# A change to a kernel

A Trainium2 kernel in Tile. Each change is traced through the code before it is run; then its result is given, and at the end why.

## The inputs

From the reference program:

~~~python
D_MODEL = 1024
BATCH = 1
SEQ = 512
DEPTH = 1
CHUNK = 64
EPS = 1e-6
D_MIX = D_MODEL
D_A = D_MIX // 2
A_HEADS = 4
A_HEAD_DIM = D_A // A_HEADS
GMLP_BLOCK = 128
D_B = D_MIX - D_A
B_HEADS = 4
B_KEY_DIM = D_B // B_HEADS
B_VAL_DIM = D_B // B_HEADS
D_BK = B_HEADS * B_KEY_DIM
D_BV = B_HEADS * B_VAL_DIM
D_IN = 2 * D_A + 2 * D_BK + 2 * D_BV
N_GROUPS = 4
EXPERTS_PER_GROUP = 8
N_EXPERTS = N_GROUPS * EXPERTS_PER_GROUP
TOP_K_IN_GROUP = 2
D_EXPERT = D_MODEL // 2
MOE_BLOCK = 256
DEPTH_2 = 2
N_MIXERS = 4
CONV_WIDTH = 3
CONV_DIM = D_MODEL
DIL_WINDOWS = (128, 512, 2048)
DIL_RATES = (1, 4, 16)
DIL_HEADS = 8
DIL_HEAD_DIM = D_MODEL // DIL_HEADS
DIL_DIM = DIL_HEADS * DIL_HEAD_DIM
SWA_HALF = 128
SWA_Q_HEADS = 16
SWA_KV_HEADS = 4
SWA_HEAD_DIM = 64
SWA_DIM = SWA_Q_HEADS * SWA_HEAD_DIM
DIFF_HEADS = 8
DIFF_HEAD_DIM = D_MODEL // (2 * DIFF_HEADS)
DIFF_DIM = DIFF_HEADS * 2 * DIFF_HEAD_DIM
Q_BLOCK = 128
ROPE_THETA = 10000.0
NORM_EPS = 1e-6
SUBLN_EPS = 1e-5
def setup_inputs(seed=0):
    out = dict(first_inputs(seed))
    for name, value in second_inputs(seed + 1).items():
        if name != "x":
            out[name + "_2"] = value
    return out
def setup_inputs(seed=0):
    import zlib
    import numpy as np
    out = dict(_drawn_inputs(seed))
    spreads = {}
    factors = {'gmlp_v_gain': 2.936,
     'hgrn_lower_bounds': 4.022,
     'b_group_router': 6.424,
     'b_expert_router': 3.454,
     'norm_g_2': 5.666,
     'final_g_2': 2.822}
    for name, (base, spread) in spreads.items():
        noise = np.random.default_rng([zlib.crc32(name.encode()), seed]).standard_normal(out[name].shape)
        drawn = base * np.exp(spread * noise) if base else spread * noise
        out[name] = __import__('jax').numpy.asarray(drawn.astype(out[name].dtype))
    for name, factor in factors.items():
        out[name] = (out[name] * factor).astype(out[name].dtype)
    return out
~~~

## The kernel

This version passes the check below. Parts that the changes do not touch are left out, as marked.

~~~python
from collections import deque
from functools import partial
from contextlib import ExitStack
import concourse.bass as bass
import concourse.tile as tile
from concourse import mybir
from concourse._compat import with_exitstack
F32 = mybir.dt.float32
F32R = mybir.dt.float32r
BF = mybir.dt.bfloat16
I32 = mybir.dt.int32
AF = mybir.ActivationFunctionType
OP = mybir.AluOpType
AX = mybir.AxisListType
PSUM = bass.MemoryType.PSUM
S, D = 512, 1024
KT = D // 128
NT = S // 128
NE, NG, EPG = 32, 4, 8
CAP = 64
NEXTRA = 8
NPAIR = NE // 2
HEADS = 8
EPS = 1e-6
BIG = 1.0e6
NEG = -1.0e30
SLOTS = 21
# ... lines 28 to 36 left out
):
    nc = tc.nc
    V, A, P, T = nc.vector, nc.scalar, nc.gpsimd, nc.tensor
    dbg = dbg or {}
    cp = ctx.enter_context(tc.tile_pool(name="const", bufs=1))
    wp = ctx.enter_context(tc.tile_pool(name="big", bufs=SLOTS))
    sp = ctx.enter_context(tc.tile_pool(name="small", bufs=2))
    pp = ctx.enter_context(tc.tile_pool(name="psum", bufs=8, space=PSUM))
    ctx.enter_context(tc.manual_schedule())
    live = [0]
    def W(shape, dt=F32, name="w"):
        live[0] += 1
        return wp.tile(shape, dt, tag="w", name=name)
    def free(*ts):
        live[0] -= len(ts)
    def bank(shape=(128, 512), name="ps"):
        return pp.tile(list(shape), F32, tag="b", name=name)
    def mm(o, l, r, start, stop):
        T.matmul(o, l, r, start=start, stop=stop)
    specs = []
    loaded, parts, wlive = {}, {}, [0]
    at = {"load": 0, "split": 0, "taken": 0, "reserve": 2, "ahead": 2, "depth": 2, "most": SLOTS}
    def want(src, shape, cut=True):
        specs.append((src, shape, cut))
        return len(specs) - 1
    def emit_load():
        j = at["load"]
        src, shape, _ = specs[j]
        loaded[j] = W(shape, name="ld")
        wlive[0] += 0 if specs[j][2] else 1
        nc.sync.dma_start(loaded[j], src)
        at["load"] = j + 1
    def emit_split(cuts=1):
        j = at["split"]
        while at["load"] <= j:
            emit_load()
        _, shape, cut = specs[j]
        at["split"] = j + 1
        if cut:
            raw = loaded.pop(j)
            hi = W(shape, F32R, name="hi")
            lo = W(shape, F32R, name="lo")
            parts[j] = (hi, lo)
            n = shape[1] // cuts
            for a in range(cuts):
                r = slice(a * n, (a + 1) * n)
                A.activation(hi[:, r], raw[:, r], AF.Copy)
                V.tensor_tensor(lo[:, r], raw[:, r], hi[:, r].bitcast(F32), op=OP.subtract)
                if a == cuts - 1:
                    free(raw)
                yield
    def pump():
        while (at["load"] < len(specs) and at["load"] - at["split"] < at["depth"]
               and live[0] < SLOTS - at["reserve"] and wlive[0] < at["most"]):
            emit_load()
    def presplit():
        j = at["split"]
        if j < at["load"] and j < at["taken"] + at["ahead"] and live[0] < SLOTS - 1 and specs[j][2]:
            for _ in emit_split():
                pass
    def get(j):
        while at["split"] <= j:
            for _ in emit_split():
                pass
        at["taken"] = j + 1
        return parts.pop(j) if specs[j][2] else loaded.pop(j)
    side, back = deque(), deque()
    def step(queue):
        while queue:
            try:
                next(queue[0])
                return
            except StopIteration:
                queue.popleft()
    def drain(queue=side):
        while queue:
            step(queue)
    def feat_spec(src, c0):
        return want(src[:, c0:c0 + 256].rearrange("(k p) f -> p k f", p=128), [128, 8, 256])
    def tok_spec(src, c0, order=(0, 1)):
        return [want(src[a * 512:(a + 1) * 512, c0:c0 + 512].rearrange("(k p) f -> p k f", p=128),
                     [128, 4, 512]) for a in order]
    xr = x[0].rearrange("(t p) d -> p t d", p=128)
    h = cp.tile([128, NT, D], F32, name="h")
# ... lines 121 to 129 left out
    for t in range(NT):
        nc.sync.dma_start(h[:, t, :], xr[:, t, :])
        if t == 0:
            nc.sync.dma_start(g1[:, 0, :], norm1_gain[0:1, :].to_broadcast([128, D]))
            emit_load()
    ident = cp.tile([128, 128], F32, name="ident")
    ones = cp.tile([128, 128], F32, name="ones")
    jp = cp.tile([128, 128], F32, name="jp")
    P.iota(jp, pattern=[[1, 128]], base=0, channel_multiplier=-1, allow_small_or_imprecise_dtypes=True)
    V.tensor_scalar(ident, jp, 0.0, None, op0=OP.is_equal)
    mhalf = cp.tile([128, 8], F32, name="mhalf")
    V.memset(mhalf, -0.5)
    def rstd(out, ss, n, eps, w):
        P.tensor_scalar(out, ss, 1.0 / n, eps, op0=OP.mult, op1=OP.add)
        P.tensor_tensor(out, out, mhalf[:, :w], op=OP.pow)
    class Split:
        def __init__(self):
            self.t = {}
        def quad(self, a):
            if a not in self.t:
                self.t[a] = [W([128, 4, 512], F32R, name=n) for n in ("ah", "al")]
            return self.t[a]
        def __getitem__(self, k):
            hi, lo = self.quad(k // 4)
            return hi[:, k % 4, :], lo[:, k % 4, :]
        def free(self):
            for t in self.t.values():
                free(*t)
    def sumsq(t, src, out, junk):
        if t % 4 == 2:
            V.scalar_tensor_tensor(junk[:, 1, :], src, 1.0, src, op0=OP.mult, op1=OP.mult, accum_out=out)
        else:
            A.activation(junk[:, 0, :], src, AF.Square, accum_out=out)
    def turn_split(dst, half, t, src):
        pt = bank()
        c = slice(t * 128, (t + 1) * 128)
        for k in range(4):
            T.transpose(pt[:, k * 128:(k + 1) * 128], src[:, k * 128:(k + 1) * 128], ident)
        p3 = pt.rearrange("p (k s) -> p k s", k=4)
        hi, lo = dst.quad(half)
        A.activation(hi[:, :, c], p3, AF.Copy)
        V.tensor_tensor(lo[:, :, c], p3, hi[:, :, c].bitcast(F32), op=OP.subtract)
    LB, NB2, BS, NGC, BM, CK, CC = 0, 8, 16, 20, 36, 84, 108
    NROW = 116
    rows = cp.tile([NROW, 128], F32, name="rows")
    cols = cp.tile([128, NROW], F32, name="cols")
    ph = ExitStack()
    hp_ = ph.enter_context(tc.tile_pool(name="phase1", bufs=1))
    smask = hp_.tile([128, 512], F32, name="smask")
    cm_f = hp_.tile([128, 128], F32, name="cm_f")
    cmask = hp_.tile([128, 128], I32, name="cmask")
    sv = hp_.tile([128, 4, 2, 4], F32, name="sv")
    so = hp_.tile([128, 4, 4, 2], F32, name="so")
    dec = hp_.tile([128, 4, 8], F32, name="dec")
    lbt = hp_.tile([128, 6, 4], F32, name="lbt")
    lb, oml = lbt[:, 0, :], lbt[:, 1, :]
    RUN = 6
    def run_group(ps, terms, first=True, last=True):
        terms = list(terms)
        for n, (l, r) in enumerate(terms):
            mm(ps, l, r, first and n == 0, last and n == len(terms) - 1)
            if n % RUN == RUN - 1:
                yield
    def passes(pairs):
        for lh, ll, rh, rl in pairs:
            yield lh, rh
            yield lh, rl
            yield ll, rh
    def feat_job(j, act, evac, m0):
        hi, lo = get(j)
        for m in range(2):
            ps = bank()
            c = slice(m * 128, (m + 1) * 128)
            yield from run_group(ps, passes(
                (hi[:, k, c], lo[:, k, c], *act[k]) for k in range(KT)))
            evac(m0 + m, ps)
        free(hi, lo)
    def half_pass(ps, w, act, t, a, first, last):
        c = slice(t * 128, (t + 1) * 128)
        return run_group(ps, passes(
            (act[4 * a + k][0][:, c], act[4 * a + k][1][:, c], w[0][:, k, :], w[1][:, k, :])
            for k in range(4)), first, last)
    def tok_job(js, act, evac, order=(0, 1)):
        ps = {}
        for n, a in enumerate(order):
            w = get(js[n])
            for t in range(NT):
                if n == 0:
                    ps[t] = bank()
                yield from half_pass(ps[t], w, act, t, a, n == 0, n == 1)
                if n == 1:
                    evac(t, ps[t])
            free(*w)
    def tile_job(js, act, evac, order=(0, 1)):
        wts = [get(j) for j in js]
        for t in range(NT):
            ps = bank()
            for n, a in enumerate(order):
                yield from half_pass(ps, wts[n], act, t, a, n == 0, n == 1)
            evac(t, ps)
        free(*[b for w in wts for b in w])
    def drive(gen, every=2, back_every=2):
        n = 0
        for _ in gen:
            n += 1
            pump()
            presplit()
            if n % every == 0:
                step(side)
            if n % back_every == 0:
                step(back)
    mods = {}
    def mod_task(l, eng):
        acc = W([128, 2, D], name="acc")
        m = cp.tile([128, 24], F32, name=f"mod{l}")
        wms = deque()
        todo = [(part, n) for part in range(3) for n in range(4)]
        def load(part, n):
            wm = W([128, 2, D], name="wm")
            eng.dma_start(wm, w_mod_2[l, n * 256:(n + 1) * 256, part * D:(part + 1) * D]
                          .rearrange("(k p) f -> p k f", p=128))
            wms.append(wm)
        load(*todo[0])
        for i, (part, n) in enumerate(todo):
            if i + 1 < len(todo):
                load(*todo[i + 1])
            yield
            wm = wms.popleft()
            dst = acc[:, part % 2, :]
            for k in range(2):
                s = cs[:, 2 * n + k:2 * n + k + 1]
                if n + k == 0:
                    V.tensor_scalar(dst, wm[:, k, :], s, None, op0=OP.mult)
                else:
                    V.scalar_tensor_tensor(dst, wm[:, k, :], s, dst, op0=OP.mult, op1=OP.add)
                yield
            free(wm)
            if n == 3:
                for _ in range(3):
                    yield
                pc = bank()
                for j in range(8):
                    mm(pc[:, j:j + 1], dst[:, j * 128:(j + 1) * 128], ones[:, 0:1], True, True)
                b = BM + 24 * l + 8 * part
                V.tensor_tensor(m[:, 8 * part:8 * part + 8], pc[:, :8], cols[:, b:b + 8], op=OP.add)
                yield
        V.scalar_tensor_tensor(m[:, 8:16], m[:, 8:16], 1.0, cols[:, NGC + 8 * l:NGC + 8 * l + 8],
# ... lines 277 to 280 left out
    def gate_rows(l, gb):
        for a in range(2):
            pt = bank()
            for k in range(4):
                T.transpose(pt[:, k * 128:(k + 1) * 128], mods[l][2][:, 4 * a + k:4 * a + k + 1].to_broadcast([128, 128]), ident)
            A.activation(gb[:, a * 512:(a + 1) * 512], pt, AF.Copy)
    cs = cp.tile([128, 8], F32, name="cs")
    xs = [W([128, 2, D], name="xs") for _ in range(2)]
    junk = W([128, 2, D], name="junk")
    ss1 = cp.tile([128, 8], F32, name="ss1")
    nT = Split()
    def norm1(t):
        x_t = xs[t // 2][:, t % 2, :]
        sumsq(t, h[:, t, :], ss1[:, t:t + 1], junk)
        rstd(ss1[:, 4 + t:5 + t], ss1[:, t:t + 1], D, EPS, 1)
        V.scalar_tensor_tensor(x_t, h[:, t, :], ss1[:, 4 + t:5 + t], g1[:, 0, :], op0=OP.mult, op1=OP.mult)
    def turn1(t):
        for half in range(2):
            turn_split(nT, half, t, xs[t // 2][:, t % 2, half * 512:(half + 1) * 512])
# ... lines 300 to 310 left out
    wsT = rowg[:, 3, :].rearrange("p (g j) -> p g j", g=4)
    nc.sync.dma_start(rowg[:, 0, :], gmlp_v_gain[0:1, :].to_broadcast([128, 512]))
    nc.sync.dma_start(rowg[:, 1, :], hgrn_out_gain[0:1, :].to_broadcast([128, 512]))
    nc.sync.dma_start(ws, gmlp_w_s[0].rearrange("g i j -> i g j"))
    pump()
    norm1(0)
    turn1(0)
# ... lines 318 to 332 left out
        pc = bank()
# ... lines 334 to 337 left out
        V.tensor_scalar(cm_f, jp, 0.0, None, op0=OP.is_ge)
# ... lines 339 to 358 left out
    IV = W([128, 4, 512], name="iv")
    def ev_i(t, ps):
        A.activation(IV[:, t, :], ps, AF.Copy)
# ... lines 362 to 364 left out
    HA, HB = {}, {}
    HO = W([128, 4, 512], name="ho")
    def ev_f(m, ps):
        F, K = HA[m // 2][:, m % 2, :], HA[m // 2][:, 2 + m % 2, :]
        A.activation(F, ps, AF.Sigmoid)
        V.tensor_scalar(F, F, oml[:, m:m + 1], lb[:, m:m + 1], op0=OP.mult, op1=OP.add)
        V.tensor_scalar(K, F, -1.0, 1.0, op0=OP.mult, op1=OP.add)
    def ev_q(m, ps):
        Q = HB[m // 2][:, m % 2, :]
        A.activation(Q, ps, AF.Sigmoid)
        V.tensor_tensor(Q, ps, Q, op=OP.mult)
    def ch(ap):
        return ap.rearrange("p (c s) -> p c s", s=64)
    hgrn_done = []
    def hgrn(a):
# ... lines 380 to 405 left out
        SC, KDT = ([hd[:, i + l, :] for l in range(2)] for i in (0, 2))
        ST = W([128, 2, 8, 128], name="st")
# ... lines 408 to 439 left out
        for l in range(2):
# ... lines 441 to 444 left out
            for n4 in range(4):
                c = slice(n4 * 128, (n4 + 1) * 128)
                if n4:
                    mm(po[:, c], SC[l][:, c], IV[:, n4, e], True, False)
                else:
                    for b in range(2):
                        mm(po[64 * b:64 * b + 64, c], SC[l][:, b * 64:(b + 1) * 64], IV[:, n4, e], True, b == 0)
                for n in range(max(2 * n4, 1), 2 * n4 + 2):
                    b = n % 2
                    mm(po[64 * b:64 * b + 64, c], B[l][:, n * 64:(n + 1) * 64], st[:, n, :], False, True)
            po3 = po.rearrange("p (t e) -> p t e", e=128)
            sq = sp.tile([128, 512], F32, name="sq", tag="sq")
            A.activation(sq, po, AF.Square)
            V.tensor_reduce(so[:, m, :, 0], sq.rearrange("p (t e) -> p t e", e=128), axis=AX.X, op=OP.add)
            rstd(so[:, m, :, 1], so[:, m, :, 0], 128, EPS, 4)
            V.tensor_tensor(HO[:, :, e], po3, so[:, m, :, 1:2].to_broadcast([128, 4, 128]), op=OP.mult)
            yield
        free(hb, hd, ST)
# ... lines 463 to 469 left out
    GV = W([128, 4, 512], name="gv")
    def ev_v(t, ps):
        gv = GV[:, t, :]
        A.activation(gv, ps, AF.Gelu)
        sq = sp.tile([128, 512], F32, name="sq", tag="sq")
        A.activation(sq, gv, AF.Square)
        V.tensor_reduce(sv[:, t, 0, :], sq.rearrange("p (g e) -> p g e", e=128), axis=AX.X, op=OP.add)
        rstd(sv[:, t, 1, :], sv[:, t, 0, :], 128, EPS, 4)
        g3 = gv.rearrange("p (g e) -> p g e", e=128)
        V.tensor_tensor(g3, g3, sv[:, t, 1, :, None].to_broadcast([128, 4, 128]), op=OP.mult)
        V.tensor_tensor(gv, gv, rowg[:, 0, :], op=OP.mult)
    drive(tok_job(j_v, nT, ev_v), every=1)
    MX = W([128, 4, 512], name="mx")
    def gmlp_mix():
        for n in range(4):
            pm = bank()
            for g in range(4):
                c = slice(g * 128, (g + 1) * 128)
                mm(pm[:, c], wsT[:, g, :], GV[:, n, c], True, True)
            V.tensor_tensor(MX[:, n, :].rearrange("p (g e) -> p g e", e=128),
                            pm.rearrange("p (g e) -> p g e", e=128),
                            cols[:, BS:BS + 4, None].to_broadcast([128, 4, 128]), op=OP.add)
            yield
        free(GV)
    side.append(gmlp_mix())
    cT = Split()
    def ev_g(t, ps):
        while len(hgrn_done) < 2:
            step(side)
        sg = sp.tile([128, 512], F32, name="sg", tag="sg")
        A.activation(sg, ps, AF.Sigmoid)
        V.tensor_tensor(sg, sg, ps, op=OP.mult)
        V.tensor_tensor(sg, sg, rowg[:, 1, :], op=OP.mult)
        V.tensor_tensor(HO[:, t, :], HO[:, t, :], sg, op=OP.mult)
    drive(tok_job(j_g, nT, ev_g))
    free(IV)
    def cat_b():
        yield
        yield
        for t in range(NT):
            turn_split(cT, 1, t, HO[:, t, :])
            yield
        free(HO)
    side.append(cat_b())
    def cat_a(t):
        yield
        turn_split(cT, 0, t, MX[:, t, :])
        yield
    def ev_u(t, ps):
        gu = sp.tile([128, 512], F32, name="gu", tag="sg")
        A.activation(gu, ps, AF.Gelu)
        V.tensor_tensor(MX[:, t, :], MX[:, t, :], gu, op=OP.mult)
        side.append(cat_a(t))
    drive(tok_job(j_u, nT, ev_u), every=1)
    nT.free()
    free(rowg)
    jg, ju, jd = {}, {}, {}
    for p in range(NPAIR):
        for d, w in ((jg, w_gate), (ju, w_up)):
            for a in range(2):
                for e in (2 * p, 2 * p + 1):
                    d[e, a] = want(w[0, e, a * 512:(a + 1) * 512, :].rearrange("(k q) f -> q k f", q=128),
                                   [128, 4, 512], False)
        for a in range(2):
            for e in (2 * p, 2 * p + 1):
                jd[e, a] = want(w_down[0, e, :, a * 512:(a + 1) * 512].rearrange("(k q) f -> q k f", q=128),
                                [128, 4, 512], False)
    def moe_get(j):
        at["split"] = at["taken"] = j + 1
        while at["load"] <= j:
            emit_load()
        return loaded.pop(j)
    ph.close()
    ph = ExitStack()
    rp = ph.enter_context(tc.tile_pool(name="phase2", bufs=1))
    def small(shape, name, dt=F32):
        return rp.tile(shape, dt, name=name)
    wr = small([128, KT, NG + NE], "wr", F32)
    rbias = small([128, NG + NE], "rbias", F32)
    io32 = small([128, NT, NE], "io32", F32)
    P.iota(io32, pattern=[[0, NT], [1, NE]], base=0, channel_multiplier=0, allow_small_or_imprecise_dtypes=True)
    io100 = small([128, NT, NE], "io100", F32)
    V.tensor_scalar(io100, io32, -100.0, None, op0=OP.add)
    io256 = small([128, 256], "io256", F32)
    P.iota(io256, pattern=[[1, 256]], base=0, channel_multiplier=0, allow_small_or_imprecise_dtypes=True)
    pcol = small([128, NPAIR + NEXTRA], "pcol", F32)
    P.iota(pcol, pattern=[[128, NPAIR + NEXTRA]], base=0, channel_multiplier=1, allow_small_or_imprecise_dtypes=True)
    ones_b = small([128, 128], "ones_b", BF)
    V.tensor_copy(ones_b, ones)
    tri_b = small([128, 128], "tri_b", BF)
    V.tensor_scalar(tri_b, jp, 0.0, None, op0=OP.is_gt)
    P.dma_start(wr[:, :, 0:NG], w_group_router[0].rearrange("(k p) g -> p k g", p=128))
    P.dma_start(wr[:, :, NG:], w_expert_router[0].rearrange("(k p) g -> p k g", p=128))
    P.dma_start(rbias[:, 0:NG], b_group_router[0:1, :].to_broadcast([128, NG]))
    P.dma_start(rbias[:, NG:], b_expert_router[0:1, :].to_broadcast([128, NE]))
    n2c = cols[:, NB2:NB2 + 8]
    V.tensor_tensor(wr, wr, n2c[:, :, None].to_broadcast([128, KT, NG + NE]), op=OP.mult)
    hH = [W([128, 2, D], F32R, name="hH") for _ in range(2)]
    hL = [W([128, 2, D], F32R, name="hL") for _ in range(2)]
    ss2 = small([128, 3, NT], "ss2")
    lg = small([128, NT, NG + NE], "lg")
    def route_half(t, a):
        c = slice(a * 512, (a + 1) * 512)
        sq = sp.tile([128, 512], F32, name="sq", tag="sq")
# ... lines 574 to 577 left out
        nr = sp.tile([128, 4, 128], F32, name="nr", tag="sg")
# ... lines 579 to 587 left out
        if a == 0:
            V.tensor_copy(lg[:, t, :], pl[:, :NG + NE])
        else:
            V.tensor_tensor(lg[:, t, :], lg[:, t, :], pl[:, :NG + NE], op=OP.add)
            V.scalar_tensor_tensor(lg[:, t, :], lg[:, t, :], r, rbias, op0=OP.mult, op1=OP.add)
            split_in(t)
        yield
    def split_in(t):
        r = ss2[:, 2, t:t + 1]
        H = hH[t // 2][:, t % 2, :]
        A.activation(H, h[:, t, :], AF.Copy, scale=r)
        V.scalar_tensor_tensor(hL[t // 2][:, t % 2, :], h[:, t, :], r, H.bitcast(F32), op0=OP.mult, op1=OP.subtract)
    def ev_o(a):
        def ev(t, ps):
            c = slice(a * 512, (a + 1) * 512)
            V.tensor_tensor(h[:, t, c], h[:, t, c], ps, op=OP.add)
            side.append(route_half(t, a))
        return ev
    at["depth"], at["reserve"], at["most"] = 30, 4, 8
    drive(tok_job(j_o[0], cT, ev_o(0), (1, 0)), every=1)
    drain(back)
    free(MX)
    at["reserve"] = 2
    drive(tile_job(j_o[1], cT, ev_o(1), (1, 0)), every=1)
    cT.free()
    if "h1" in dbg:
        nc.sync.dma_start(dbg["h1"].rearrange("(t p) d -> p t d", p=128), h)
    at["reserve"], at["most"] = 0, 14
    pump()
    drain()
    def bc(ap, shape):
        return ap.to_broadcast(shape)
    gl = lg[:, :, 0:NG]
    el = lg[:, :, NG:]
# ... lines 622 to 627 left out
    mb = small([128, NT, NE], "mb", BF)
    def first_max(src, n, io, m, idx, oh, tmp):
        V.tensor_reduce(m, src, axis=AX.X, op=OP.max)
        V.tensor_tensor(tmp, src, bc(m[:, :, None], [128, NT, n]), op=OP.is_equal)
        V.scalar_tensor_tensor(tmp, tmp, -100.0, io, op0=OP.mult, op1=OP.add)
        V.tensor_reduce(idx, tmp, axis=AX.X, op=OP.min)
        V.tensor_tensor(oh, io100, bc(idx[:, :, None], [128, NT, n]), op=OP.is_equal) if n == NE else \
            V.tensor_tensor(oh, io100[:, :, :NG], bc(idx[:, :, None], [128, NT, n]), op=OP.is_equal)
    first_max(gl, NG, io32[:, :, :NG], gm, gi, ga, gb)
    V.tensor_tensor(gb, gl, bc(gm[:, :, None], [128, NT, NG]), op=OP.subtract)
    A.activation(gb, gb, AF.Exp)
    V.tensor_scalar(ga, ga, -NEG, NEG, op0=OP.mult, op1=OP.add)
# ... lines 640 to 646 left out
    V.tensor_tensor(mb, on1[0], on1[1], op=OP.add)
    pr = bank()
    for t in range(NT):
        c = slice(t * NE, (t + 1) * NE)
        for u in range(t + 1):
            mm(pr[:, c], ones_b if u < t else tri_b, mb[:, u, :], u == 0, u == t)
    c = slice(NT * NE, (NT + 1) * NE)
    for u in range(NT):
        mm(pr[:, c], ones_b, mb[:, u, :], u == 0, u == NT - 1)
    rk = small([128, 2, NT], "rk")
    cnt = small([128, NE], "cnt")
    for c in range(2):
        V.tensor_tensor(eb, pr[:, :NT * NE].rearrange("p (t e) -> p t e", e=NE), on1[c], op=OP.mult)
        V.tensor_reduce(rk[:, c, :], eb, axis=AX.X, op=OP.add)
    V.tensor_copy(cnt, pr[:, NT * NE:(NT + 1) * NE])
    sl, ov = small([128, 2, NT], "sl"), small([128, 2, NT], "ov")
    V.tensor_scalar(sl, ii, float(CAP), 100.0 * CAP, op0=OP.mult, op1=OP.add)
    V.tensor_tensor(sl, sl, rk, op=OP.add)
    V.tensor_scalar(ov, rk, float(CAP), BIG, op0=OP.is_ge, op1=OP.mult)
    V.tensor_tensor(sl, sl, ov, op=OP.add)
    V.tensor_reduce(gs, gb, axis=AX.X, op=OP.add)
    V.tensor_tensor(tq, mx[:, 1, :], mx[:, 0, :], op=OP.subtract)
    A.activation(w2, tq, AF.Exp)
    V.tensor_scalar(w1, w2, 1.0, None, op0=OP.add)
    V.tensor_tensor(w1, w1, gs, op=OP.mult)
    V.reciprocal(w1, w1)
    V.tensor_tensor(w2, w2, w1, op=OP.mult)
    RW = W([128, 4, 512], name="RW")
    def rows_of(n, src):
        pt = bank()
        for t in range(NT):
            T.transpose(pt[:, t * 128:(t + 1) * 128], bc(src[:, t:t + 1], [128, 128]), ident)
        if n % 2:
            A.activation(RW[:, n, :], pt, AF.Copy)
        else:
            V.tensor_copy(RW[:, n, :], pt)
    for n, src in enumerate((sl[:, 0, :], sl[:, 1, :], w1, w2)):
        rows_of(n, src)
    at["reserve"], at["most"] = 0, 12
    pump()
    XT, OT, OHT = {}, {}, {}
    wsl = small([128, 2, NPAIR + NEXTRA], "wsl")
    s256 = small([128, 2, NT], "s256")
    def gather(q):
        V.tensor_scalar(s256, sl, -256.0 * q, None, op0=OP.add)
        og = W([128, 2, NT, 256], F32R, name="og")
        ohr = og[:, 0]
        for t in range(NT):
            V.tensor_scalar(og[:, 1, t, :], io256, s256[:, 0, t:t + 1], None, op0=OP.is_equal)
            V.scalar_tensor_tensor(ohr[:, t, :], io256, s256[:, 1, t:t + 1], og[:, 1, t, :].bitcast(F32),
                                   op0=OP.is_equal, op1=OP.add)
        XT[q] = W([128, KT, 256], name="XT")
        for k in range(KT):
            px = bank()
            n = 0
            for t in range(NT):
                for src in (hH, hL):
                    mm(px[:, :256], src[t // 2][:, t % 2, k * 128:(k + 1) * 128], ohr[:, t, :], n == 0, n == 7)
                    n += 1
            A.activation(XT[q][:, k, :], px[:, :256], AF.Copy, scale=n2c[:, k:k + 1])
        free(og)
    def two_half(ps, lhs, ws, n):
        for k in range(n):
            for e in range(2):
                mm(ps[64 * e:64 * e + 64], lhs(e, k), ws[e, k // 4][:, k % 4, :], k == 0, k == n - 1)
    def pair(p, fetch, between, last=False, drop=False):
        X = XT[p // 2]
        off = (p % 2) * 128
        ms = W([128, 4, 512], name="ms")
        sil, ht = ms[:, 0, :], ms[:, 1, :]
        tmp = sp.tile([128, 512], F32, name="tmp", tag="sq")
        oht = sp.tile([128, 512], F32R, name="oht", tag="sg")
        pc = pcol[:, p:p + 1]
        V.tensor_scalar(tmp, RW[:, 0, :], pc, None, op0=OP.is_equal)
        V.scalar_tensor_tensor(oht, RW[:, 1, :], pc, tmp, op0=OP.is_equal, op1=OP.add)
        for c in range(2):
            V.scalar_tensor_tensor(tmp, RW[:, c, :], pc, RW[:, 2 + c, :], op0=OP.is_equal, op1=OP.mult,
                                   accum_out=wsl[:, c, p:p + 1])
        V.tensor_tensor(wsl[:, 0, p:p + 1], wsl[:, 0, p:p + 1], wsl[:, 1, p:p + 1], op=OP.add)
        def wfree(ws):
            wlive[0] -= len(ws)
            free(*ws.values())
            ws.clear()
            pump()
        pg, pu = bank(), bank()
        for n, ps in enumerate((pg, pu)):
            for a in range(2):
                ws = {(e, 0): fetch(n, e, a) for e in range(2)}
                for k in range(4):
                    for e in range(2):
                        mm(ps[64 * e:64 * e + 64], X[:, 4 * a + k, off + 64 * e:off + 64 * e + 64],
                           ws[e, 0][:, k, :], a + k == 0, 4 * a + k == 7)
                wfree(ws)
        if drop:
            free(X)
        A.activation(sil, pg, AF.Silu)
        V.tensor_tensor(sil, sil, pu, op=OP.mult)
        between()
        pt = bank()
        for k in range(4):
            T.transpose(pt[:, k * 128:(k + 1) * 128], sil[:, k * 128:(k + 1) * 128], ident)
        A.activation(ht, pt, AF.Copy)
        free(ms)
        O = W([128, 2, D], F32R, name="O")
        OT[p] = (O[:, 0, :], O[:, 1, :], O)
        OHT[p] = oht
        for a in range(2):
            po = bank()
            c = slice(a * 512, (a + 1) * 512)
            ws = {(e, 0): fetch(2, e, a) for e in range(2)}
            two_half(po, lambda e, k: ht[:, k * 128 + 64 * e:k * 128 + 64 * e + 64], ws, 4)
            wfree(ws)
            A.activation(OT[p][0][:, c], po, AF.Copy, scale=wsl[:, 0, p:p + 1])
            V.scalar_tensor_tensor(OT[p][1][:, c], po, wsl[:, 0, p:p + 1], O[:, 0, c].bitcast(F32),
                                   op0=OP.mult, op1=OP.subtract)
            if last:
                combine(p, (a,))
    def combine(p, halves=(0, 1)):
        for t in range(NT):
            for a in halves:
                c = slice(a * 512, (a + 1) * 512)
                pb = bank()
                for n in range(2):
                    mm(pb, OHT[p][:, t * 128:(t + 1) * 128], OT[p][n][:, c], n == 0, n == 1)
                V.tensor_tensor(h[:, t, c], h[:, t, c], pb, op=OP.add)
        if halves[-1] == 1:
            free(OT[p][2])
    def static(p):
        return lambda n, e, a: moe_get(jd[2 * p + e, a] if n == 2 else (jg, ju)[n][2 * p + e, a])
    gather(0)
    for p in range(NPAIR):
        def between():
            if p:
                combine(p - 1)
            if p % 2 and p < NPAIR - 1:
                gather(p // 2 + 1)
        pair(p, static(p), between, p == NPAIR - 1, p % 2)
        at["most"] = 10
    xb, xe = small([128, 4, NE], "xb"), small([1, 16, NE], "xe")
    xi, xj = small([1, 17], "xi", I32), small([1, 16], "xj")
    xbas = small([128, 2, NT], "xbas")
    V.tensor_scalar(xb[:, 0, :], cnt, float(CAP), None, op0=OP.is_gt)
    for n in range(2, S // CAP):
        V.scalar_tensor_tensor(xb[:, 0, :], cnt, float(CAP * n), xb[:, 0, :], op0=OP.is_gt, op1=OP.add)
    V.tensor_tensor_scan(xb[:, 1, :], ones[:, :NE], xb[:, 0, :], 0.0, op0=OP.mult, op1=OP.add)
    V.tensor_tensor(xb[:, 2, :], xb[:, 1, :], xb[:, 0, :], op=OP.subtract)
    V.tensor_tensor(xe, xb[0:1, 1:2, :].to_broadcast([1, 16, NE]), io256[0:1, 0:16, None].to_broadcast([1, 16, NE]),
                    op=OP.is_le)
    V.tensor_reduce(xj, xe, axis=AX.X, op=OP.add)
    V.tensor_scalar(xi[:, 0:16], xj, float(NE - 1), None, op0=OP.min)
    V.tensor_copy(xi[:, 16:17], xb[0:1, 1, NE - 1:NE])
    n_more = nc.values_load(xi[0:1, 16:17], min_val=0, max_val=16)
    def dynamic(j):
        ex = [nc.sync.value_load(xi[0:1, 2 * j + e:2 * j + e + 1], min_val=0, max_val=NE - 1) for e in range(2)]
        def fetch(n, e, a):
            t = W([128, 4, 512], name="wx")
            wlive[0] += 1
            src = (w_gate, w_up, w_down)[n][0, bass.ds(ex[e], 1)]
            src = src[:, :, a * 512:(a + 1) * 512] if n == 2 else src[:, a * 512:(a + 1) * 512, :]
            nc.sync.dma_start(t, src.rearrange("o (k q) f -> q (o k) f", q=128))
            return t
        return fetch
    def more_codes():
        for c in range(2):
            V.tensor_tensor(eb, on1[c], xb[:, 2:3, :].to_broadcast([128, NT, NE]), op=OP.mult)
            V.tensor_reduce(xbas[:, c, :], eb, axis=AX.X, op=OP.add)
        V.tensor_scalar(xbas, xbas, float(CAP), CAP * (NE - 1.0), op0=OP.mult, op1=OP.add)
        V.tensor_tensor(xbas, xbas, rk, op=OP.add)
        V.tensor_scalar(ov, rk, float(CAP), -BIG, op0=OP.is_lt, op1=OP.mult)
        V.tensor_tensor(sl, xbas, ov, op=OP.add)
        rows_of(0, sl[:, 0, :])
        rows_of(1, sl[:, 1, :])
    def more(j):
        gather(NPAIR // 2 + j // 2)
        pair(NPAIR + j, dynamic(j), lambda: None, True, True)
    at["most"] = 0
    with tc.If(n_more > 0):
        more_codes()
        more(0)
    with tc.If(n_more > 2):
        for j in range(1, NEXTRA):
            with tc.If(n_more > 2 * j):
                more(j)
    at["most"] = 10
    free(*hL, *hH, RW)
    ph.close()
    ph = ctx.enter_context(ExitStack())
    rp = ph.enter_context(tc.tile_pool(name="phase3", bufs=1))
    if "h2" in dbg:
        nc.sync.dma_start(dbg["h2"].rearrange("(t p) d -> p t d", p=128), h)
    def load_row(src):
        t = W([128, 2, D], name="row")
        nc.scalar.dma_start(t[:, 0, :], src.to_broadcast([128, D]))
        return t
    ci = conv_w_in_2[0]
    j_c = [[feat_spec(ci, g * D + 256 * j) for g in (1, 2, 0, 3)] for j in range(4)]
    j_co = [tok_spec(conv_w_out_2[0], 512 * a) for a in range(2)]
    di = dil_w_in_2[0]
    j_d = [[feat_spec(di, g * D + 256 * hp) for g in (3, 4, 5, 0, 1, 2, 6, 7)] for hp in range(4)]
    j_do = [tok_spec(dil_w_out_2[0], 512 * a) for a in range(2)]
    def norm_part(t, xs2, junk, ss, fg=None):
        c = h[:, t, :]
        if fg is not None:
            sumsq(t, c, ss[:, 0, t:t + 1], junk)
            rstd(ss[:, 1, t:t + 1], ss[:, 0, t:t + 1], D, EPS, 1)
            V.scalar_tensor_tensor(c, c, ss[:, 1, t:t + 1], fg[:, 0, :], op0=OP.mult, op1=OP.mult)
        sumsq(t + 1, c, ss[:, 2, t:t + 1], junk)
        rstd(ss[:, 3, t:t + 1], ss[:, 2, t:t + 1], D, EPS, 1)
        V.tensor_scalar(xs2[t // 2][:, t % 2, :], c, ss[:, 3, t:t + 1], None, op0=OP.mult)
    def norm_evac(l, banks, dst, order=False):
        sh, sc, _ = mods[l]
        for k in range(KT):
            val = sp.tile([128, 512], F32, name="sq", tag="sq")
            src, out_ = banks[k], val
            if order:
                src = src.rearrange("p (i c) -> p c i", c=4)
                out_ = val.rearrange("p (c i) -> p c i", c=4)
            hi, lo = dst[k]
            A.activation(out_, src, AF.Identity, bias=sh[:, k:k + 1], scale=sc[:, k:k + 1])
            if k % 2:
                A.activation(hi, val, AF.Copy)
            else:
                V.tensor_copy(hi, val)
            V.tensor_tensor(lo, val, hi.bitcast(F32), op=OP.subtract)
    def transposes(t, xs2, banks, ks):
        for k in ks:
            T.transpose(banks[k][:, t * 128:(t + 1) * 128], xs2[t // 2][:, t % 2, k * 128:(k + 1) * 128], ident)
    at.update(ahead=2, depth=2, reserve=2, most=SLOTS)
    fg = load_row(final_gain[None, :])
    xs = [W([128, 2, D], name="xs") for _ in range(2)]
    junk = W([128, 2, D], name="junk")
    ssx = rp.tile([128, 4, NT], F32, name="ssx")
    banks = [bank(name="tb") for _ in range(KT)]
    for t in range(NT):
        norm_part(t, xs, junk, ssx, fg)
        transposes(t, xs, banks, range(KT))
    if "x2" in dbg:
        nc.sync.dma_start(dbg["x2"].rearrange("(t p) d -> p t d", p=128), h)
    free(*xs, junk, fg)
    hT = Split()
    norm_evac(0, banks, hT)
    yT = Split()
    back.append(mod_task(1, P))
    consts2 = {}
    def mask_task():
        rope = rp.tile([128, 4, 512], F32, name="rope")
        nc.scalar.dma_start(rope[:, 0, :], rope_cos)
        nc.scalar.dma_start(rope[:, 1, :], rope_sin)
        msk = rope[:, 2:4, :].bitcast(BF).rearrange("p a (b f) -> p (a b) f", b=2)
        for c in range(4):
            md = sp.tile([128, 512], F32, name="md", tag="sg")
            P.iota(md.rearrange("p (c j) -> p c j", c=4), pattern=[[-1, 4], [-4, 128]], base=c,
                   channel_multiplier=4, allow_small_or_imprecise_dtypes=True)
            V.tensor_tensor(md, md, md, op=OP.mult)
            V.tensor_scalar(msk[:, c, :], md, 4096.0, NEG, op0=OP.is_gt, op1=OP.mult)
            yield
        m2k = rp.tile([128, 256], F32, name="m2k")
        V.tensor_tensor(m2k[:, 0:128], jp, jp, op=OP.mult)
        V.tensor_scalar(m2k[:, 0:128], m2k[:, 0:128], 4096.0, NEG, op0=OP.is_gt, op1=OP.mult)
        md = sp.tile([128, 512], F32, name="md", tag="sg")
        mi = md[:, 0:128].bitcast(I32)
        V.tensor_scalar(mi, jp, 0.25, None, op0=OP.mult)
        V.tensor_scalar(md[:, 128:256], mi, 4.0, None, op0=OP.mult)
        V.tensor_tensor(md[:, 128:256], md[:, 128:256], jp, op=OP.is_equal)
        V.tensor_scalar(m2k[:, 128:256], md[:, 128:256], -NEG, NEG, op0=OP.mult, op1=OP.add)
        consts2["m"] = (rope, msk, m2k)
        yield
    back.append(mask_task())
    CV = {}
    def ev_conv(j, g):
        def ev(m, ps):
            if g == 0 and m == 0:
                CV[j] = W([128, 2, 2, 512], name="cv")
            k = 2 * j + m
# ... lines 921 to 929 left out
            elif g == 2:
                V.tensor_tensor(cv, ps, cv, op=OP.mult)
            else:
                A.activation(t, ps, AF.Silu)
                V.tensor_tensor(cv, cv, t, op=OP.mult)
                hi, lo = yT[k]
                A.activation(hi, cv, AF.Copy)
                V.tensor_tensor(lo, cv, hi.bitcast(F32), op=OP.subtract)
                if m == 1:
                    free(CV[j])
        return ev
    for j in range(4):
        for g in range(4):
# ... lines 943 to 945 left out
    def gated(l, gb):
        gate_rows(l, gb)
        def add(t, a, ps):
            c = slice(a * 512, (a + 1) * 512)
            tm = sp.tile([128, 512], F32, name="sg", tag="sg")
            V.tensor_tensor(tm, ps, gb[:, c], op=OP.mult)
            V.tensor_tensor(h[:, t, c], h[:, t, c], tm, op=OP.add)
        return add
    xs = [W([128, 2, D], name="xs") for _ in range(2)]
    junk = W([128, 2, D], name="junk")
    gb0 = W([128, 2, D], name="gb")
    add0 = gated(0, gb0[:, 0, :])
    def ev_co(a, t, ps):
        add0(t, a, ps)
        if a == 1:
            norm_part(t, xs, junk, ssx)
# ... lines 962 to 971 left out
    hT = Split()
    norm_evac(1, banks, hT, True)
    rope, msk, m2k = consts2["m"]
    yT = Split()
    QK, ZV = {}, {}
    SCALE = 128.0 ** -0.5
    def ev_rope(hp, g, kq):
        def ev(m, ps):
            dst = QK[hp, g][:, 2 * kq + m, :]
            sw = sp.tile([128, 512], F32, name="sq", tag="sq")
            A.activation(sw[0:64], ps[64:128], AF.Copy)
            A.activation(sw[64:128], ps[0:64], AF.Copy)
            V.tensor_tensor(dst, ps, rope[:, 0, :], op=OP.mult)
            P.tensor_tensor(sw, sw, rope[:, 1, :], op=OP.mult)
            V.tensor_tensor(dst, dst, sw, op=OP.add)
        return ev
    def v_job(hp):
        hi, lo = get(j_d[hp][6])
        v = ZV[hp][:, 2:4, :].rearrange("p a (b f) -> p (a b) f", b=2)
        for t in range(NT):
            ps = bank()
            c = slice(t * 128, (t + 1) * 128)
            yield from run_group(ps[:, :256], passes(
                (hT[k][0][:, c], hT[k][1][:, c], hi[:, k, :], lo[:, k, :])
                for k in range(KT)))
            A.activation(v[:, t, :], ps[:, :256], AF.Copy)
        free(hi, lo)
    def ev_z(hp):
        def ev(m, ps):
            A.activation(ZV[hp][:, m, :], ps, AF.Silu)
        return ev
    st8 = rp.tile([128, 2, 8], F32, name="st8")
    def attend(hp, m):
# ... lines 1005 to 1007 left out
        v = ZV[hp][:, 2:4, :].rearrange("p a (b f) -> p (a b) f", b=2)[:, :, m * 128:(m + 1) * 128]
        at_ = W([128, 2, 1024], name="at")
        pT = W([128, 4, 512], name="pT")
        def score(c):
            cs_ = slice(c * 128, (c + 1) * 128)
            s1, s2 = bank(), bank()
            mm(s1, q[0][:, cs_], k_[0], True, True)
            for g in (1, 2):
                mm(s2[:, (g - 1) * 128:g * 128], q[g][:, cs_], k_[g][:, cs_], True, True)
            p = at_[:, c % 2, :]
            st = st8[:, c % 2, :]
# ... lines 1019 to 1026 left out
        def turn(c):
            pt = bank()
            for j in range(4):
                T.transpose(pt[:, j * 128:(j + 1) * 128], at_[:, c % 2, j * 128:(j + 1) * 128], ident)
            A.activation(pT[:, :, c * 128:(c + 1) * 128], pt.rearrange("p (j s) -> p j s", j=4), AF.Copy)
# ... lines 1032 to 1044 left out
        y = sp.tile([128, 512], F32, name="sq", tag="sq")
# ... lines 1046 to 1048 left out
        A.activation(hi, y, AF.Copy)
        V.tensor_tensor(lo, y, hi.bitcast(F32), op=OP.subtract)
        free(at_, pT)
        if m == 1:
# ... lines 1053 to 1071 left out
    ssf = rp.tile([128, 2, NT], F32, name="ssf")
    outr = out[0].rearrange("(t p) d -> p t d", p=128)
    def ev_do(a, t, ps):
        add1(t, a, ps)
        if a == 1:
            c = h[:, t, :]
            sumsq(t, c, ssf[:, 0, t:t + 1], junk)
            rstd(ssf[:, 1, t:t + 1], ssf[:, 0, t:t + 1], D, EPS, 1)
            V.scalar_tensor_tensor(ot[t // 2][:, t % 2, :], c, ssf[:, 1, t:t + 1], fg2[:, 0, :],
                                   op0=OP.mult, op1=OP.mult)
            nc.sync.dma_start(outr[:, t, :], ot[t // 2][:, t % 2, :])
# ... lines 1083 to 1086 left out
_INS = ['x', 'norm1_gain', 'w_in', 'gmlp_v_gain', 'gmlp_w_s', 'gmlp_b_s', 'hgrn_lower_bounds',
# ... lines 1088 to 1091 left out
def _rope_tables():
    import numpy as np
    inv = np.float32(10000.0) ** (-np.arange(0, 128, 2, dtype=np.float32) / np.float32(128))
    ang = np.arange(S, dtype=np.float32)[:, None] * inv[None, :].astype(np.float32)
    order = np.arange(S).reshape(128, 4).T.reshape(-1)
    c, s = np.cos(ang)[order].T, np.sin(ang)[order].T
    return (np.ascontiguousarray(np.concatenate([c, c], 0), np.float32),
            np.ascontiguousarray(np.concatenate([-s, s], 0), np.float32))
def kernel(**inputs):
# ... lines 1101 to 1108 left out
    for name, a in given.items():
        arrays[f"in_{name}_dram"] = a
        args.append(nc.dram_tensor(f"in_{name}_dram", a.shape, mybir.dt.from_np(a.dtype),
                                   kind="ExternalInput").ap())
    args.append(nc.dram_tensor("out_0_dram", (1, S, D), F32, kind="ExternalOutput").ap())
# ... lines 1114 to 1118 left out
~~~

## The check

Each version is built for the chip and then run in the instruction-level simulator with its race detector on. The run must end, and the outputs must be finite and agree with the reference within bounds. A version can fail by a data race, a semaphore race, a deadlock, NaN or inf, wrong values, a read of memory that it has not written, or a refusal by the build. The simulator fills memory that was never written with NaN and refuses most reads of bytes that still belong to an earlier tile. Tile gives a tile its slot at its first write; tiles of one tag take their slots in the order in which the code first writes them, while other ready work may be reordered; a deadlock over slots is found when the kernel is built. The race detector takes semaphore waits and drains, with what follows from them, as order. Queue order serves between TensorE's matmuls and transposes, except in the row-tile case below; on another engine it does not order a compute instruction's write after an earlier compute instruction's read, whatever the distance. It also counts as data races, when nothing orders them, two engines on one PSUM bank and 32-partition quadrant, reads included; two matmuls from different row tiles of one tiling mode into one bank and quadrant; and two Pool instructions in which different Q7 cores both read or both write the same 16 partitions, the cores being counted from each operand's start partition. A wait on an engine's compute instruction covers its earlier compute instructions. Most reads of SBUF or PSUM bytes last written under another tensor's name are refused, padding included.

## Change 1, to the kernel above

~~~diff
--- before.py
+++ after.py
@@ -687,8 +687,8 @@
     XT, OT, OHT = {}, {}, {}
     wsl = small([128, 2, NPAIR + NEXTRA], "wsl")
     s256 = small([128, 2, NT], "s256")
-    def gather(q):
-        V.tensor_scalar(s256, sl, -256.0 * q, None, op0=OP.add)
+    def gather(q, codes=None):
+        V.tensor_scalar(s256, sl if codes is None else codes, -256.0 * q, None, op0=OP.add)
         og = W([128, 2, NT, 256], F32R, name="og")
         ohr = og[:, 0]
         for t in range(NT):
@@ -773,29 +773,21 @@
             free(OT[p][2])
     def static(p):
         return lambda n, e, a: moe_get(jd[2 * p + e, a] if n == 2 else (jg, ju)[n][2 * p + e, a])
-    gather(0)
-    for p in range(NPAIR):
-        def between():
-            if p:
-                combine(p - 1)
-            if p % 2 and p < NPAIR - 1:
-                gather(p // 2 + 1)
-        pair(p, static(p), between, p == NPAIR - 1, p % 2)
-        at["most"] = 10
     xb, xe = small([128, 4, NE], "xb"), small([1, 16, NE], "xe")
     xi, xj = small([1, 17], "xi", I32), small([1, 16], "xj")
     xbas = small([128, 2, NT], "xbas")
-    V.tensor_scalar(xb[:, 0, :], cnt, float(CAP), None, op0=OP.is_gt)
-    for n in range(2, S // CAP):
-        V.scalar_tensor_tensor(xb[:, 0, :], cnt, float(CAP * n), xb[:, 0, :], op0=OP.is_gt, op1=OP.add)
-    V.tensor_tensor_scan(xb[:, 1, :], ones[:, :NE], xb[:, 0, :], 0.0, op0=OP.mult, op1=OP.add)
-    V.tensor_tensor(xb[:, 2, :], xb[:, 1, :], xb[:, 0, :], op=OP.subtract)
-    V.tensor_tensor(xe, xb[0:1, 1:2, :].to_broadcast([1, 16, NE]), io256[0:1, 0:16, None].to_broadcast([1, 16, NE]),
-                    op=OP.is_le)
-    V.tensor_reduce(xj, xe, axis=AX.X, op=OP.add)
-    V.tensor_scalar(xi[:, 0:16], xj, float(NE - 1), None, op0=OP.min)
-    V.tensor_copy(xi[:, 16:17], xb[0:1, 1, NE - 1:NE])
-    n_more = nc.values_load(xi[0:1, 16:17], min_val=0, max_val=16)
+    def count_more():
+        V.tensor_scalar(xb[:, 0, :], cnt, float(CAP), None, op0=OP.is_gt)
+        for n in range(2, S // CAP):
+            V.scalar_tensor_tensor(xb[:, 0, :], cnt, float(CAP * n), xb[:, 0, :], op0=OP.is_gt, op1=OP.add)
+        V.tensor_tensor_scan(xb[:, 1, :], ones[:, :NE], xb[:, 0, :], 0.0, op0=OP.mult, op1=OP.add)
+        V.tensor_tensor(xb[:, 2, :], xb[:, 1, :], xb[:, 0, :], op=OP.subtract)
+        V.tensor_tensor(xe, xb[0:1, 1:2, :].to_broadcast([1, 16, NE]), io256[0:1, 0:16, None].to_broadcast([1, 16, NE]),
+                        op=OP.is_le)
+        V.tensor_reduce(xj, xe, axis=AX.X, op=OP.add)
+        V.tensor_scalar(xi[:, 0:16], xj, float(NE - 1), None, op0=OP.min)
+        V.tensor_copy(xi[:, 16:17], xb[0:1, 1, NE - 1:NE])
+        return nc.values_load(xi[0:1, 16:17], min_val=0, max_val=16)
     def dynamic(j):
         ex = [nc.sync.value_load(xi[0:1, 2 * j + e:2 * j + e + 1], min_val=0, max_val=NE - 1) for e in range(2)]
         def fetch(n, e, a):
@@ -813,12 +805,24 @@
         V.tensor_scalar(xbas, xbas, float(CAP), CAP * (NE - 1.0), op0=OP.mult, op1=OP.add)
         V.tensor_tensor(xbas, xbas, rk, op=OP.add)
         V.tensor_scalar(ov, rk, float(CAP), -BIG, op0=OP.is_lt, op1=OP.mult)
-        V.tensor_tensor(sl, xbas, ov, op=OP.add)
-        rows_of(0, sl[:, 0, :])
-        rows_of(1, sl[:, 1, :])
+        V.tensor_tensor(xbas, xbas, ov, op=OP.add)
+        for c in range(2):
+            rows_of(c, xbas[:, c, :])
     def more(j):
-        gather(NPAIR // 2 + j // 2)
+        gather(NPAIR // 2 + j // 2, xbas)
         pair(NPAIR + j, dynamic(j), lambda: None, True, True)
+    gather(0)
+    n_more = None
+    for p in range(NPAIR):
+        def between():
+            if p:
+                combine(p - 1)
+            if p % 2 and p < NPAIR - 1:
+                gather(p // 2 + 1)
+        pair(p, static(p), between, p == NPAIR - 1, p % 2)
+        at["most"] = 10
+        if p == 0:
+            n_more = count_more()
     at["most"] = 0
     with tc.If(n_more > 0):
         more_codes()
@@ -872,6 +876,7 @@
         for k in ks:
             T.transpose(banks[k][:, t * 128:(t + 1) * 128], xs2[t // 2][:, t % 2, k * 128:(k + 1) * 128], ident)
     at.update(ahead=2, depth=2, reserve=2, most=SLOTS)
+    pump()
     fg = load_row(final_gain[None, :])
     xs = [W([128, 2, D], name="xs") for _ in range(2)]
     junk = W([128, 2, D], name="junk")
~~~

### Trace

1. The diff, hunk by hunk.
 - `gather(q, codes=None)`: the first `V.tensor_scalar` reads `codes` or `sl`, both [128, 2, NT], and writes `s256`.
 - The static loop and `gather(0)` leave their old place. The counting code becomes `count_more()`, writing `xb`, `xe`, `xj`, `xi` and ending in `nc.values_load`.
 - `more_codes`: the last add writes `xbas` instead of `sl`, and `rows_of` takes `xbas[:, c, :]` for c = 0, 1.
 - `more(j)` passes `xbas`. The static loop now follows these definitions, and `n_more = count_more()` runs once, after `pair(0, ...)`.
 - Phase 3: one `pump()` after `at.update(...)`, touching the "w" slots, the sync queue and the counters.

2. `gather` in the static loop. It runs for q = 0 and then at p = 1, 3, ..., 13, giving q = 1 to 7. All use `codes=None`, so all read `sl`. `sl` is last written by `V.tensor_tensor(sl, sl, ov, op=OP.add)` before `rows_of`, and nothing writes it later. The bodies are unchanged.

3. Are the names defined before the loop uses them? `count_more` reads `cnt` (written from `pr` right after the ranks), `ones[:, :NE]`, `io256` (by its iota) and CAP. All are written before `gather(0)`. `xb`, `xe`, `xi`, `xj` and `xbas` come from `small(...)`, now called before the loop. Their names are distinct in a bufs=1 pool, so none shares a slot, and the phase-2 byte total does not move.

4. `count_more` by hand.
 - `xb[:, 0, :]` is `cnt > 64`, plus one for each of 128, 192, ..., 448 exceeded (n = 2 to 7).
 - The scan writes `xb[:, 1, :]`, and the subtract writes `xb[:, 2, :]`.
 - `xe` is one partition by 16 by 32. The reduce writes `xj` [1, 16]. Then `xi[:, 0:16]` and `xi[:, 16:17]` are written, so all 17 elements have a writer before any read.
 - The operands, engine and start partition 0 are as before.
 - Each same-engine read-after-write needs a semaphore on VectorE, because the Trainium skill says its DRAIN does not make one safe. Tile emits these from tracked accesses, and no access here is hidden from tracking.

5. Is anything that the count needs, or that it produces, overwritten during pairs 1 to 15? `pair` writes `tmp`, `oht`, `wsl`, `ms`, `O` and "w" tiles. `gather` writes `s256`, `og` and `XT`. `combine` writes `h`. None names `xb`, `xi` or `cnt`. `xb[:, 2:3, :]` is read in `more_codes` and `xi` in `dynamic`, both with the values from p = 0. `count_more` in turn writes nothing that `pair` or `combine` reads.

6. `nc.values_load(xi[0:1, 16:17], ...)` now sits in mid stream, so each engine it serves must wait for the VectorE copy into `xi`. Can this close a cycle?
 - The copy depends only on earlier VectorE work.
 - That VectorE work depends on pair 0 and earlier code.
 - The sync engine comes to its load behind prefetches emitted by `pump` in `wfree`. Each takes a slot only when `live[0] < SLOTS - reserve`, with reserve 0, that is with at most 20 live tiles. Its slot was therefore freed by code already written, and those waits point backwards too.
 - No engine waits on code after its own load, so no cycle forms. The cost is a stall around pair 1.

7. Does the value survive to `tc.If(n_more > 0)`? Between the load and the If there are only static DMAs and compute. `static(p)` uses no registers. The only other `value_load`s are in `dynamic`, inside the Ifs, where they also stood before. `n_more` is the value returned by the load, not a register rewritten by the kernel.

8. `more_codes` on `xbas`. The values are:
 - the reduce writes `xbas[:, c, :]` for both c;
 - then come the scale by 64 plus 64*31, and + `rk`;
 - `ov` becomes -1e6 where `rk < 64`;
 - `xbas + ov` is stored in place.
 The old code put the same sum in `sl`. In place with equal in and out patterns, each element is read before its own write. For an extra block 0 of expert e the code is 64*(base + 31) + rank with rank >= 64, so it starts at 64*32 = 2048 = 256*8, which is `gather(8)`. Unneeded tokens are far negative and match no column.

9. `rows_of(c, xbas[:, c, :])`: for c = 0 VectorE copies into `RW[:, 0, :]`; for c = 1 ScalarE copies into `RW[:, 1, :]`. Inside, `src[:, t:t + 1]` of a [128, 4] slice has the same shape as the `sl` slice had. Could the write meet pair 15's reads of `RW`? The VectorE reads in `pair(15)` come first, and the ScalarE write needs a wait on them. It is a tracked write-after-read on one tile, with the same engines as before.

10. `more(j)`, j = 0, 1, 7. `gather` gets q = 8, 8, 11 and reads `xbas`. For j >= 1 the read lies in the If for `n_more > 2`, which implies `n_more > 0`, so `xbas` was written by then. `xbas` does not change between extra pairs, and neither did `sl`. For j = 7, `pcol` column 23 is 128*23 = 2944, and 256*11 + 128 = 2944, so they agree.

11. Nothing after the Ifs reads `sl` or `xbas` in the printed code. `free(*hL, *hH, RW)` and `ph.close()` are unchanged.

12. The new `pump()`. Have the MoE specs run out, so that it loads the right ones?
 - The fetch order per pair is gate a0 e0, e1, a1 e0, e1, then up, then down, which is the `want` order.
 - The last `moe_get` therefore sets `split` to the MoE end, equal to `load`.
 - The specs after that are `j_c[0][0]` and `j_c[0][1]`, both cut. With depth 2 exactly two loads go out, [128, 8, 256] fp32 = 8 KiB, one slot each.
 - `wlive`: every fetch adds one and `wfree` subtracts, so it is 0, below 21.

13. Can two early loads starve the slots? Printed live tiles then are 2 loads + `fg` + two `xs` + `junk` = 6. After their free, `hT` adds 4, giving 6 again. Anything left from `mod_task` is partly unseen, but 15 slots remain. Inside `drive`, `get` and `pump` would load the same two before long, so later peaks are governed by the same guards. `get(j)` finds the raw tile in `loaded` and splits it under its own name. The two DMAs need the slots' earlier users finished, including users inside the Ifs. Tile orders that, as the sync loads follow the Ifs in code. The eight transpose banks are not touched.

14. Forecast. No step reaches a fault. The riskiest new access is the mid-loop load of `xi`, closed by `V.tensor_copy(xi[:, 16:17], ...)` directly before it and by every wait pointing to earlier code. Next is `xbas` read in `gather(q, xbas)`, closed by its write in `more_codes` under a weaker condition. What remains is how the builder treats a value held over a long stretch, and the unseen part of `mod_task`. The version is expected to pass.

Verdict before the run: it passes the check (chance of passing: 88 in 100).

### Result

The version passed the check.

## Why change 1 passed

A near version deadlocked:

~~~text
DeadlockException: Deadlock detected!
Tile og_4482 (needed by I-4460, BassTileConditionalBlock from kernel.py::824) is waiting for a slot of tag 'w' of pool 'big' (bufs=21); only 7 of that tag's slots are held (by RW_1893, RX_1925, XT_4318, hH_1412, hH_1413, hL_1414, hL_1415), but this control-flow block can't start until as many are free as its body uses.
If the tiles on a line above must be live at the same time, raise bufs= for their tag or give some of them another tag.
  line 1126, in kernel: with _tile.TileContext(nc) as tc:
~~~

From that version to this one (the hunks that bear on the fault; 7 others are left out):

~~~diff
--- before.py
+++ after.py
@@ -809,36 +808,29 @@
         V.tensor_tensor(xbas, xbas, ov, op=OP.add)
         for c in range(2):
-            rows_of(RX, c, xbas[:, c, :])
+            rows_of(c, xbas[:, c, :])
     def more(j):
         gather(NPAIR // 2 + j // 2, xbas)
-        pair(NPAIR + j, dynamic(j), RX, lambda: None, True, True)
-    RX = W([128, 2, 512], name="RX")
-    P.memset(RX, 0.0)
+        pair(NPAIR + j, dynamic(j), lambda: None, True, True)
     gather(0)
-    LATE = NPAIR - 2
     n_more = None
     for p in range(NPAIR):
-        if p == LATE:
-            combine(p - 1)
-            at["most"] = 0
-            with tc.If(n_more > 0):
-                more_codes()
-                more(0)
-            with tc.If(n_more > 2):
-                for j in range(1, NEXTRA):
-                    with tc.If(n_more > 2 * j):
-                        more(j)
-            at["most"] = 0
         def between():
-            if p and p != LATE:
+            if p:
                 combine(p - 1)
             if p % 2 and p < NPAIR - 1:
                 gather(p // 2 + 1)
-        at["last"] = jg[2 * LATE, 0] if p < LATE else len(specs)
-        pair(p, static(p), RW, between, p == NPAIR - 1, p % 2)
-        at["most"] = 10 if p < LATE else 0
+        pair(p, static(p), between, p == NPAIR - 1, p % 2)
+        at["most"] = 10
         if p == 0:
             n_more = count_more()
-    free(RX)
+    at["most"] = 0
+    with tc.If(n_more > 0):
+        more_codes()
+        more(0)
+    with tc.If(n_more > 2):
+        for j in range(1, NEXTRA):
+            with tc.If(n_more > 2 * j):
+                more(j)
+    at["most"] = 10
     free(*hL, *hH, RW)
     ph.close()
~~~

The place that could most easily break is the entry to the Tile `If` blocks. By the near version's message, such a block "can't start until as many are free as its body uses". In the passing version both top-level blocks follow the static loop. By then the last `pair` has freed its `XT` through `if drop: free(X)`, the last `combine` has freed `O`, and all the expert weights have been taken and freed. `at["most"] = 0` and the used-up specs keep prefetches out. Five "w" tiles are then live: `RW`, two `hH`, two `hL`. That leaves 16 of 21.

The near version ran the blocks at `if p == LATE:`, between pairs 13 and 14. It held seven, and the message lists them: `RX_1925` from `RX = W([128, 2, 512], name="RX")`, `XT_4318`, likely the `XT[7]` gathered during pair 13 for pairs 14 and 15, and the same five. With 14 free, the block that needs `og_4482` could not start. So the body needs more than 14 and, since this version builds, at most 16.

The early count is safe because `xi` is written just before `values_load`, and nothing printed rewrites it, or rewrites `xbas` after `more_codes`, before their last reads. That part also stands in the near version, whose message does not complain of it.

The trace in hindsight. The forecast was right. Steps 4 to 8 and 10 decided it: every name that `count_more` and `more_codes` write is produced before its first read, and the codes agree (2048 = 256*8, 2944 = 128*23). There is one omission: steps 6 and 13 weigh slots for prefetches and phase 3, but no step counts the slots free at entry to the `If` blocks (16), which is where the near version failed. The result settles the doubt about a value held from pair 0 to the `If`, and the one in step 13 about `mod_task`, whose lines are partly left out, as far as this build and simulator run go. Behaviour on a chip is not run.

To carry over. When work is moved around a Tile `If`, count the tiles of each tag live at its entry: a tile held across it that its body does not use, like `XT` here, counts against it.
